# A change to a kernel

A Trainium2 kernel in Tile. Each change is traced through the code before it is run; then its result is given, and at the end why.

## The inputs

From the reference program:

~~~python
D_MODEL = 1024
BATCH = 1
SEQ = 512
DEPTH = 2
GRID_W = 64
CTX_LEN = 256
N_MIXERS = 2
N_LAYERS_NA = (DEPTH + N_MIXERS - 1) // N_MIXERS
N_LAYERS_LRU = DEPTH // N_MIXERS
N_SUBLAYERS = 3
N_MOD = 3 * N_SUBLAYERS
FFN_HIDDEN = 256 * ((8 * D_MODEL // 3 + 255) // 256)
NA_HEADS = 16
NA_HEAD_DIM = D_MODEL // NA_HEADS
NA_WIN_ROWS = 8
NA_WIN_COLS = 16
ROPE_BASE = 10000.0
ROPE_PAIRS_PER_AXIS = NA_HEAD_DIM // 4
LRU_WIDTH = 5 * D_MODEL // 4
LRU_BLOCKS = 10
LRU_BLOCK_W = LRU_WIDTH // LRU_BLOCKS
LRU_C = 8.0
CONV_W = 4
CONV_PAD_LEFT = 2
CONV_PAD_RIGHT = CONV_W - 1 - CONV_PAD_LEFT
RMS_EPS = 1e-6
FFN_RES_WEIGHT = 0.5
kernel_name = 'hybrid_natten_rglru_macaron_dit'
_drawn_inputs = setup_inputs
def setup_inputs(seed: int = 0) -> dict:
    key = jax.random.key(seed)
    ks = jax.random.split(key, 24)
    f32 = jnp.float32
    def nrm(k, shape, scale):
        return jax.random.normal(k, shape, f32) * scale
    a_pow = jax.random.uniform(ks[21], (N_LAYERS_LRU, 2, LRU_WIDTH), f32, 0.9, 0.999)
    s = a_pow ** (1.0 / LRU_C)
    return {
        'x': nrm(ks[0], (BATCH, SEQ, D_MODEL), 1.0),
        'c': nrm(ks[1], (BATCH, D_MODEL), 1.0),
        'ctx': nrm(ks[2], (BATCH, CTX_LEN, D_MODEL), 1.0),
        'c_ctx': nrm(ks[3], (D_MODEL,), 1.0),
        'ada_w': nrm(ks[4], (DEPTH, D_MODEL, N_MOD * D_MODEL), D_MODEL ** -0.5),
        'ada_b': nrm(ks[5], (DEPTH, N_MOD * D_MODEL), 0.01),
        'norm_pre': 1.0 + nrm(ks[6], (DEPTH, N_SUBLAYERS, D_MODEL), 0.05),
        'norm_post': 1.0 + nrm(ks[7], (DEPTH, N_SUBLAYERS, D_MODEL), 0.05),
        'ffn_w_gate': nrm(ks[8], (DEPTH, 2, D_MODEL, FFN_HIDDEN), D_MODEL ** -0.5),
        'ffn_w_up': nrm(ks[9], (DEPTH, 2, D_MODEL, FFN_HIDDEN), D_MODEL ** -0.5),
        'ffn_w_down': nrm(ks[10], (DEPTH, 2, FFN_HIDDEN, D_MODEL), FFN_HIDDEN ** -0.5),
        'na_w_qkv': nrm(ks[11], (N_LAYERS_NA, D_MODEL, 3 * D_MODEL), D_MODEL ** -0.5),
        'na_w_o': nrm(ks[12], (N_LAYERS_NA, D_MODEL, D_MODEL), D_MODEL ** -0.5),
        'na_rpb': nrm(ks[13], (N_LAYERS_NA, NA_HEADS, 2 * NA_WIN_ROWS - 1, 2 * NA_WIN_COLS - 1), 0.1),
        'lru_w_in': nrm(ks[14], (N_LAYERS_LRU, D_MODEL, 2 * LRU_WIDTH), D_MODEL ** -0.5),
        'lru_conv_w': nrm(ks[15], (N_LAYERS_LRU, CONV_W, LRU_WIDTH), CONV_W ** -0.5),
        'lru_conv_b': nrm(ks[16], (N_LAYERS_LRU, LRU_WIDTH), 0.01),
        'lru_w_a': nrm(ks[17], (N_LAYERS_LRU, 2, LRU_BLOCKS, LRU_BLOCK_W, LRU_BLOCK_W), LRU_BLOCK_W ** -0.5),
        'lru_b_a': nrm(ks[18], (N_LAYERS_LRU, 2, LRU_WIDTH), 0.01),
        'lru_w_x': nrm(ks[19], (N_LAYERS_LRU, 2, LRU_BLOCKS, LRU_BLOCK_W, LRU_BLOCK_W), LRU_BLOCK_W ** -0.5),
        'lru_b_x': nrm(ks[20], (N_LAYERS_LRU, 2, LRU_WIDTH), 0.01),
        'lru_lambda': jnp.log(s) - jnp.log1p(-s),
        'lru_w_o': nrm(ks[22], (N_LAYERS_LRU, LRU_WIDTH, D_MODEL), LRU_WIDTH ** -0.5),
    }
def setup_inputs(seed=0):
    import zlib
    import numpy as np
    out = dict(_drawn_inputs(seed))
    spreads = {}
    factors = {'na_rpb': 4.676, 'lru_conv_b': 8.0, 'lru_b_a': 64.0, 'lru_b_x': 46.347}
    for name, (base, spread) in spreads.items():
        noise = np.random.default_rng([zlib.crc32(name.encode()), seed]).standard_normal(out[name].shape)
        drawn = base * np.exp(spread * noise) if base else spread * noise
        out[name] = jnp.asarray(drawn.astype(out[name].dtype))
    for name, factor in factors.items():
        out[name] = (out[name] * factor).astype(out[name].dtype)
    return out
~~~

## The kernel

This version passes the check below. Parts that the changes do not touch are left out, as marked.

~~~python
import numpy as np
import concourse.bass as bass
import concourse.tile as tile
from concourse import mybir
from contextlib import ExitStack
F32 = mybir.dt.float32
F32R = mybir.dt.float32r
AF = mybir.ActivationFunctionType
ALU = mybir.AluOpType
PSUM = bass.MemoryType.PSUM
D = 1024
KT = 8
S, SC = 512, 256
NTOK = S + SC
FH = 2816
LW = 1280
NH, HD = 16, 64
NEG = -1.0e30
ROUNDS = [[(0, 0), (0, 1)], [(0, 3), (0, 4)], [(0, 2), (0, 5)], [(0, 6), (0, 7)], [(0, 8), (1, 2)],
          [(1, 0), (1, 1)], [(1, 3), (1, 4)], [(1, 5), (1, 8)], [(1, 6), (1, 7)]]
WHERE = {m: (r, 2 * j) for r, ms in enumerate(ROUNDS) for j, m in enumerate(ms)}
LRU_MANUAL = 0
class Tokens:
    def __init__(self, buf, sizes):
        self.g, self.where, o, t = [], {}, 0, 0
        for m in sizes:
            n = 128 * m
            v = buf[:, o:o + 2 * KT * n].rearrange("p (q k n) -> p q k n", q=2, k=KT)
            self.g.append(v)
            for i in range(m):
                self.where[t + i] = v[:, :, :, i * 128:(i + 1) * 128]
            o, t = o + 2 * KT * n, t + m
        self.sizes = sizes
    def tile(self, t):
        return self.where[t]
class Net:
    def __init__(self, tc, a, out, stop=None):
        self.tc, self.nc, self.a, self.out, self.stop = tc, tc.nc, a, out, stop
        self.clk, self.pend, self.units = 0.0, [], []
    def poll(self):
        while self.pend and self.pend[0][0] <= self.clk:
            self.pend.pop(0)[2]()
    def need(self, toks):
        while any(t in toks for _, t, _ in self.pend):
            self.pend.pop(0)[2]()
    def later(self, tok, lat, step, fn):
        ready = self.clk + lat
        if self.pend:
            ready = max(ready, self.pend[-1][0] + step)
        self.pend.append((ready, tok, fn))
    def ps(self, name):
        return self.psum.tile([128, 512], F32, name=name, tag="ps")
    def raw(self):
        return self.rawp.tile([128, 2048], F32, name="raw", tag="raw")
    def split(self, raw, eng="scalar"):
        nc = self.nc
        w = self.wp.tile([128, 2, 1024], F32R, name="w", tag="w")
        if eng == "scalar":
            nc.scalar.copy(w[:, 0], raw)
        else:
            nc.gpsimd.tensor_scalar(w[:, 0], raw, 1.0, 0.0, op0=ALU.mult, op1=ALU.add)
        nc.vector.tensor_sub(w[:, 1], raw, w[:, 0].bitcast(F32))
        return w
    def load_w(self, src, shape, eng="scalar"):
        raw = self.raw()
        n = int(np.prod(shape))
        self.nc.sync.dma_start(raw[:, :n].rearrange("p (a b) -> p a b", a=shape[0]), src)
        return [self.split(raw[:, i:i + 1024], eng) for i in range(0, n, 1024)]
    def mm3(self, ps, l, r, first, last):
        t = self.nc.tensor
        n = int(np.prod(ps.shape[1:]))
        self.clk += 3 * max(0.107, n / 2400.0 + 0.0025)
        t.matmul(ps, l[0], r[0], start=first, stop=False)
        t.matmul(ps, l[0], r[1], start=False, stop=False)
        t.matmul(ps, l[1], r[0], start=False, stop=last)
    def round_to(self, hi, lo, src, eng_hi="scalar"):
        nc = self.nc
        if eng_hi == "scalar":
            nc.scalar.copy(hi, src)
        elif eng_hi == "vector":
            nc.vector.tensor_copy(hi, src)
        else:
            nc.gpsimd.tensor_scalar(hi, src, 1.0, 0.0, op0=ALU.mult, op1=ALU.add)
        nc.vector.tensor_sub(lo, src, hi.bitcast(F32))
    def ada_units(self, rounds):
        nc, a = self.nc, self.a
        todo = [(r, kt) for r in rounds for kt in range(KT)]
        raws, ps = {}, {}
        def load(k):
            if k >= len(todo):
                return
            r, kt = todo[k]
            raws[k] = self.arp.tile([128, 2048], F32, name="araw", tag="araw")
            for j, (i, m) in enumerate(ROUNDS[r]):
                nc.sync.dma_start(raws[k][:, j * 1024:(j + 1) * 1024],
                                  a["ada_w"][i, kt * 128:(kt + 1) * 128, m * 1024:(m + 1) * 1024])
        def step(k):
            r, kt = todo[k]
            if kt == 0:
                ps[r] = self.ps("ada")
            for j in range(4):
                nc.tensor.matmul(ps[r][32 * j:32 * j + 32], self.ccol[:, kt], raws[k][:, j * 512:(j + 1) * 512],
                                 start=kt == 0, stop=kt == KT - 1)
            self.clk += 0.92
            load(k + self.arp_bufs)
            if kt == KT - 1:
                bb = self.adap.tile([128, 512], F32, name="bb", tag="bb")
                nc.sync.dma_start(bb, a["ada_rows"][r])
                gg = self.adap.tile([128, 512], F32, name="gg", tag="gg")
                nc.sync.dma_start(gg, a["gain_rows"][r])
                nc.vector.scalar_tensor_tensor(bb, ps[r], self.mod_c[:, r:r + 1], bb, op0=ALU.add, op1=ALU.add)
                nc.vector.scalar_tensor_tensor(gg, bb, self.mod_c[:, 9 + r:10 + r], gg, op0=ALU.mult, op1=ALU.mult)
                nc.sync.dma_start(self.mod[r], gg)
        for q in range(self.arp_bufs):
            load(q)
        return [lambda k=k: step(k) for k in range(len(todo))]
    def start(self, pool, hT):
        nc, a = self.nc, self.a
        blks, raws = {}, {}
        w0 = (a["ffn_w_gate"][0, 0], a["ffn_w_up"][0, 0])
        def load_blk(kt):
            if kt < KT:
                blks[kt] = []
                for m in range(2):
                    y = (2 * kt + m) % 6
                    b = self.yp.tile([128, KT, 128], F32, name=f"blk{m}", tag=f"y{y}")
                    nc.sync.dma_start(b, a["ada_w"][0, :, m * 1024 + kt * 128:m * 1024 + (kt + 1) * 128]
                                      .rearrange("(k p) n -> p k n", p=128))
                    blks[kt].append(b)
        def load_w(h):
            raw = self.raw()
            for g in range(2):
                nc.sync.dma_start(raw[:, g * 1024:(g + 1) * 1024].rearrange("p (k n) -> p k n", k=4),
                                  w0[g][h * 512:(h + 1) * 512, :256].rearrange("(k p) n -> p k n", p=128))
            raws[h] = raw
        def load_x(t):
            x = pool.tile([128, 1024], F32, name="x", tag="x", bufs=3)
            if t >= 4:
                nc.sync.dma_start(x, a["ctx"][0, (t - 4) * 128:(t - 3) * 128])
            else:
                nc.sync.dma_start(x, a["x"][t * 128:(t + 1) * 128])
            return x
        xT = pool.tile([128, KT, NTOK], F32, name="xT")
        def turn(t, x):
            rs = self.rstd(pool, x)
            nc.vector.tensor_scalar(x, x, rs, None, op0=ALU.mult)
            for q in range(2):
                p = self.ps("nt")
                for k in range(4):
                    nc.tensor.transpose(p[:, k * 128:(k + 1) * 128], x[:, (4 * q + k) * 128:(4 * q + k + 1) * 128], self.ident)
                dst = xT[:, 4 * q:4 * q + 4, t * 128:(t + 1) * 128]
                (nc.scalar.copy if q else nc.vector.tensor_copy)(dst, p.rearrange("p (k n) -> p k n", k=4))
        AB, Rs = {}, {}
        def mod(kt):
            ps = self.ps("ada")
            for m in range(2):
                for k in range(2):
                    for j in range(4):
                        nc.tensor.matmul(ps[32 * j:32 * j + 32, m * 128:(m + 1) * 128], self.ccol[:, 2 * j + k],
                                         blks[kt][m][:, 2 * j + k], start=k == 0, stop=k == 1)
            R = Rs[kt] = pool.tile([128, 256], F32, name="R", tag="R", bufs=2)
            nc.vector.tensor_copy(R, ps[:, :256])
            load_blk(kt + 3)
        def mod_cols(kt):
            R = Rs[kt]
            pa = self.ps("ab")
            for m in range(2):
                nc.tensor.matmul(pa[:, 2 * m:2 * m + 2], R[:, m * 128:(m + 1) * 128], self.sel, start=True, stop=True)
            ab = AB[kt] = pool.tile([128, 4], F32, name="ab", tag="ab", bufs=2)
            c = self.cols0
            nc.vector.tensor_scalar(ab[:, 0:2], pa[:, 0:2], c[:, kt:kt + 1], None, op0=ALU.add)
            nc.vector.tensor_scalar(ab[:, 2:4], pa[:, 2:4], c[:, 8 + kt:9 + kt], 1.0, op0=ALU.add, op1=ALU.add)
            nc.vector.tensor_scalar(ab[:, 2:4], ab[:, 2:4], c[:, 16 + kt:17 + kt], None, op0=ALU.mult)
        hv = self.hbuf.rearrange("p (j q k n) -> p j q k n", j=2, q=2, k=KT)
        def h_block(kt):
            ab = AB[kt]
            h = pool.tile([128, NTOK], F32, name="h0", tag="h0", bufs=1)
            for c, sl in enumerate((slice(0, S), slice(S, NTOK))):
                nc.vector.tensor_scalar(h[:, sl], xT[:, kt, sl], ab[:, 2 + c:3 + c], ab[:, c:c + 1], op0=ALU.mult, op1=ALU.add)
            self.round_to(hv[:, :, 0, kt], hv[:, :, 1, kt], h.rearrange("p (j n) -> p j n", j=2))
        acc, wt = {}, {}
        def gemm(kt):
            for g, c, j in ((0, 0, 0), (0, 0, 1), (0, 1, 0), (0, 1, 1), (1, 0, 0), (1, 0, 1)):
                if kt == 0:
                    acc[g, c, j] = self.ps("acc")
                w = wt[g, kt // 4].rearrange("p q (k n) -> p q k n", k=4)[:, :, kt % 4, c * 128:(c + 1) * 128]
                self.mm3(acc[g, c, j][:, :384], [w[:, 0], w[:, 1]], [hT.g[j][:, 0, kt], hT.g[j][:, 1, kt]],
                         kt == 0, kt == KT - 1)
        def weights(h):
            for g in range(2):
                wt[g, h] = self.split(raws[h][:, g * 1024:(g + 1) * 1024])
# ... lines 192 to 220 left out
    def fill(self):
        if self.units:
            self.units.pop(0)()
    def mod_row(self, pool, i, m, ctx, name):
        r, j = WHERE[i, m]
        t = pool.tile([128, 2, 512], F32, name=name, tag="pab", bufs=4)
        ap = self.mod[r]
        self.nc.sync.dma_start(t, bass.AP(tensor=ap.tensor, offset=ap.offset + (32 * j + ctx) * 512,
                                          ap=[[0, 128], [32 * 512, 2], [1, 512]]))
        return t.rearrange("p a b -> p (a b)")
    def rstd(self, pool, src):
        nc = self.nc
        junk = pool.tile([128, 1024], F32, name="junk", tag="junk", bufs=1)
        ms = pool.tile([128, 1], F32, name="ms", tag="ms", bufs=6)
        nc.scalar.activation(junk, src, AF.Square, scale=1.0 / 32.0, accum_out=ms)
        nc.gpsimd.tensor_scalar(ms, ms, 1e-6, None, op0=ALU.add)
        nc.gpsimd.tensor_tensor(ms, ms, self.mhalf, op=ALU.pow)
        return ms
    def mods(self, pool, res, nrm, ctx):
        return (self.mod_row(pool, res[0], 3 * res[1] + 2, ctx, "P") if res else None,
                self.mod_row(pool, nrm[0], 3 * nrm[1] + 1, ctx, "A") if nrm else None,
                self.mod_row(pool, nrm[0], 3 * nrm[1], ctx, "B") if nrm else None)
    def boundary(self, pool, res, nrm, toks, hT=None):
        nc = self.nc
        held = None
        for t in toks:
            ctx = int(t >= 4)
            if held != ctx:
                P, A, B = self.mods(pool, res, nrm, ctx)
                held = ctx
            x = pool.tile([128, 1024], F32, name="x", tag="x", bufs=3)
# ... lines 252 to 267 left out
            if nrm:
                rs = self.rstd(pool, x)
                n = pool.tile([128, 1024], F32, name="n", tag="n", bufs=2)
                nc.vector.scalar_tensor_tensor(n, x, rs, A, op0=ALU.mult, op1=ALU.mult)
                nc.gpsimd.tensor_add(n, n, B)
                def turn(t=t, n=n):
                    for q in range(2):
                        p = self.ps("nt")
                        for k in range(4):
                            nc.tensor.transpose(p[:, k * 128:(k + 1) * 128],
                                                n[:, (4 * q + k) * 128:(4 * q + k + 1) * 128], self.ident)
                        self.clk += 0.86
                        hs = hT.tile(t)[:, :, 4 * q:4 * q + 4]
                        self.round_to(hs[:, 0], hs[:, 1], p.rearrange("p (k n) -> p k n", k=4))
                self.later(t, 14.0 if res else 9.0, 5.0, turn)
    def new_hT(self, sizes):
        return Tokens(self.hbuf, sizes)
    def new_Y(self):
        return [self.yp.tile([128, 1024], F32, name=f"y{t}", tag=f"y{t}") for t in range(6)]
# ... lines 287 to 300 left out
    def up_proj(self, wts, hT, j, c):
        self.poll()
        t0 = sum(hT.sizes[:j])
        self.need(range(t0, t0 + hT.sizes[j]))
        n = 128 * hT.sizes[j]
        g = hT.g[j]
        ps = self.ps("up")
        for kt in range(KT):
            w = wts[kt // 4].rearrange("p q (k n) -> p q k n", k=4)[:, :, kt % 4, c * 128:(c + 1) * 128]
            self.mm3(ps[:, :n], [w[:, 0], w[:, 1]], [g[:, 0, kt], g[:, 1, kt]], kt == 0, kt == KT - 1)
        return ps[:, :n]
    def ffn(self, i, s, hT, halves, rounds, after, begun=None):
# ... lines 313 to 317 left out
        self.units = self.ada_units(rounds)
        wg, wu, wd = a["ffn_w_gate"][i, f], a["ffn_w_up"][i, f], a["ffn_w_down"][i, f]
        NP = FH // 256
        ht, dw = {}, {}
        acc, gw, uw = begun or (None, None, None)
        def gate_up(p, j, g, u):
            st = {}
            for c in range(2):
                ps = acc[0, c, j][:, :n] if acc and not p else self.up_proj(g, hT, j, c)
                st[c] = pool.tile([128, n], F32, name="s", tag="s", bufs=4)
                nc.scalar.activation(st[c], ps, AF.Silu)
            for c in range(2):
                ps = acc[1, c, j][:, :n] if acc and not p and not c else self.up_proj(u, hT, j, c)
                h32 = pool.tile([128, n], F32, name="h32", tag="h32", bufs=3)
                nc.vector.tensor_mul(h32, ps, st[c])
                h = ht[p, c, j] = pool.tile([128, 2, n], F32R, name="h", tag="h", bufs=6)
                self.round_to(h[:, 0], h[:, 1], h32)
        def dn(p, j):
            t0 = halves[j][0]
            self.down(lambda c, t: [ht[p, c, j][:, q, (t - t0) * 128:(t - t0 + 1) * 128] for q in range(2)],
                      dw[p], halves[j], p == 0)
        for p in range(NP):
# ... lines 340 to 342 left out
            else:
                g = self.load_w(wg[:, cols].rearrange("(k p) n -> p k n", p=128), (8, 256))
                u = self.load_w(wu[:, cols].rearrange("(k p) n -> p k n", p=128), (8, 256))
            gate_up(p, 0, g, u)
# ... lines 347 to 362 left out
    def rows_gemm(self, hT, w, cols, groups, evac):
        wts = [t for half in range(2) for t in
               self.load_w(w[half * 512:(half + 1) * 512, cols].rearrange("(k p) n -> p k n", p=128), (4, 512))]
        for toks in groups:
            ps = {}
            for k2 in range(4):
                for t in toks:
# ... lines 370 to 373 left out
                    for k in range(2):
                        kt = k2 * 2 + k
                        self.mm3(ps[t], [hT.tile(t)[:, q, kt] for q in range(2)],
# ... lines 377 to 379 left out
    def qkv(self, hT, pool, QT, KTt, V):
        nc, a = self.nc, self.a
        rope = pool.tile([128, 4, 2, 2, HD], F32, name="rope")
        nc.sync.dma_start(rope, a["rope"])
        for hb in range(2):
            for kind, dst in enumerate((QT, KTt, None)):
                def evac(t, ps, kind=kind, dst=dst, hb=hb):
# ... lines 387 to 389 left out
                    t1 = pool.tile([128, 512], F32, name="t1", tag="t1", bufs=4)
                    if t < 4:
                        t2 = pool.tile([128, 512], F32, name="t2", tag="t2", bufs=2)
# ... lines 393 to 402 left out
                    def turn():
                        p = self.ps("qt")
                        for k in range(4):
                            nc.tensor.transpose(p[:, k * 128:(k + 1) * 128], t1[:, k * 128:(k + 1) * 128], self.ident)
                        self.clk += 0.86
                        nc.scalar.copy(dst[:, 4 * hb:4 * hb + 4, t * 128:(t + 1) * 128],
                                       p.rearrange("p (k n) -> p k n", k=4))
# ... lines 410 to 412 left out
    def attention(self, pool, psum, QT, KTt, V, OT):
        nc, a = self.nc, self.a
        mask = pool.tile([128, 7, 128], F32, name="mask")
        nc.sync.dma_start(mask, a["na_mask"])
        bias = {}
        def load_bias(hp):
            for h in range(2):
                raw = pool.tile([128, 8, 48], F32, name="rpb", tag="rpb", bufs=2)
# ... lines 421 to 426 left out
                bm = bias[hp, h] = pool.tile([128, 7, 128], F32, name="bm", tag="bm", bufs=4)
# ... lines 428 to 433 left out
        def span(t):
            if t >= 4:
                return 0, 0, 0
            g0, g1 = max(0, t - 1), min(3, t + 1)
            return g0, (g1 - g0 + 1) * 128, 0 if t == 0 else 5 if t == 3 else 2
        def scores(i):
# ... lines 440 to 444 left out
            for h in range(2):
                bank = psum.tile([128, 512], F32, name="sl", tag="s", bufs=4)
# ... lines 447 to 449 left out
                psc[h] = bank[:, nl:n] if n <= 512 else psum.tile([128, 512], F32, name="sc", tag="s", bufs=4)[:, :256]
            for h in range(2):
                nc.tensor.matmul(psc[h], q[h], KTt[64 * h:64 * h + 64, hp, 512:768], start=True, stop=True)
            st = pool.tile([128, 12], F32, name="st", tag="st", bufs=4)
            P = Ps[i] = [pool.tile([128, 640], F32, name="P", tag="P", bufs=4) for h in range(2)]
            sb = {}
            for h in range(2 if nl else 0):
                sb[h] = pool.tile([128, 384], F32, name="sb", tag="sb", bufs=3)[:, :nl]
                nc.vector.tensor_tensor_reduce(
                    out=sb[h], in0=psl[h], in1=bias[hp, h][:, bo:bo + nl // 128].rearrange("p g n -> p (g n)"),
                    scale=1.0, scalar=NEG, op0=ALU.add, op1=ALU.max, accum_out=st[:, h:h + 1])
            for h in range(2):
                nc.vector.reduce_max(st[:, 2 + h:3 + h], psc[h], axis=mybir.AxisListType.X)
            if nl:
                nc.vector.tensor_max(st[:, 2:4], st[:, 0:2], st[:, 2:4])
            nc.vector.tensor_scalar(st[:, 4:6], st[:, 2:4], -1.0, None, op0=ALU.mult)
            for h in range(2):
                if nl:
                    nc.scalar.activation(P[h][:, :nl], sb[h], AF.Exp, bias=st[:, 4 + h:5 + h], accum_out=st[:, 6 + h:7 + h])
                nc.scalar.activation(P[h][:, nl:n], psc[h], AF.Exp, bias=st[:, 4 + h:5 + h], accum_out=st[:, 8 + h:9 + h])
            if nl:
                nc.vector.tensor_add(st[:, 8:10], st[:, 6:8], st[:, 8:10])
            nc.vector.reciprocal(st[:, 10:12], st[:, 8:10])
            Ds[i] = []
            for h in range(2):
                dg = pool.tile([128, 128], F32, name="dg", tag="dg", bufs=4)
                nc.vector.tensor_scalar(dg, self.ident, st[:, 10 + h:11 + h], None, op0=ALU.mult)
                Ds[i].append(dg)
        def probs(i):
            hp, t = units[i]
            nl = span(t)[1]
            nb = nl // 128
            PT = PTs[i] = pool.tile([128, 2, 640], F32, name="PT", tag="PT", bufs=2)
            for h in range(2 if nl else 0):
                pp = psum.tile([128, 512], F32, name="ptl", tag="pt", bufs=3)
                for b in range(nb):
                    nc.tensor.matmul(pp[:, b * 128:(b + 1) * 128], Ps[i][h][:, b * 128:(b + 1) * 128], Ds[i][h], start=True, stop=True)
                nc.scalar.copy(PT[:, h, :nl], pp[:, :nl])
            pp = psum.tile([128, 2, 256], F32, name="ptc", tag="pt", bufs=3)
            for h in range(2):
                for b in range(2):
                    nc.tensor.matmul(pp[:, h, b * 128:(b + 1) * 128], Ps[i][h][:, nl + b * 128:nl + (b + 1) * 128], Ds[i][h],
                                     start=True, stop=True)
            nc.vector.tensor_copy(PT[:, :, nl:nl + 256], pp)
        def values(i):
            hp, t = units[i]
            g0, nl, _ = span(t)
            blocks = list(range(g0, g0 + nl // 128)) + [4, 5]
            o = psum.tile([128, 512], F32, name="o", tag="o", bufs=1)[:, :128]
            for bi, kb in enumerate(blocks):
                for h in range(2):
                    nc.tensor.matmul(o[64 * h:64 * h + 64], V[kb][:, (2 * hp + h) * 64:(2 * hp + h + 1) * 64],
                                     PTs[i][:, h, bi * 128:(bi + 1) * 128], start=bi == 0, stop=bi == len(blocks) - 1)
            ot = OT.tile(t)[:, :, hp]
            self.round_to(ot[:, 0], ot[:, 1], o)
        load_bias(0)
        for i in range(len(units) + 2):
            if i < len(units):
                hp, t = units[i]
                if t == 2 and hp < 7:
                    load_bias(hp + 1)
                scores(i)
            if 0 <= i - 2:
                values(i - 2)
            if 0 <= i - 1 < len(units):
                probs(i - 1)
    def attn_out(self, OT, after):
        self.Y = self.new_Y()
        for j, toks in enumerate(((0, 1, 2), (3, 4, 5))):
            for h in range(2):
                def evac(t, ps, h=h):
                    self.nc.scalar.copy(self.Y[t][:, h * 512:(h + 1) * 512], ps)
                self.rows_gemm(OT, self.a["na_w_o"][0], slice(h * 512, (h + 1) * 512), (toks,), evac)
            after(j)
    def lru_params(self, pool):
        nc, a = self.nc, self.a
        pc = pool.tile([128, 110], F32, name="lru_cols")
        nc.sync.dma_start(pc, a["lru_cols"])
        hb = pool.tile([128, 40], F32, name="lru_hb")
        nc.vector.tensor_scalar(hb, pc[:, 50:90], 0.5, None, op0=ALU.mult)
        lam = pc[:, 90:110]
        e = pool.tile([128, 20], F32, name="lru_e")
        s = pool.tile([128, 20], F32, name="lru_s")
        s2 = pool.tile([128, 20], F32, name="lru_s2")
        acc = pool.tile([128, 20], F32, name="lru_acc")
        ch = pool.tile([128, 20], F32, name="lru_ch")
        nc.scalar.activation(e, lam, AF.Abs)
        nc.scalar.activation(e, e, AF.Exp, scale=-1.0)
        nc.vector.tensor_scalar(s, e, 2.0, None, op0=ALU.add)
        nc.vector.reciprocal(s, s)
        nc.vector.tensor_mul(s, s, e)
        nc.vector.tensor_mul(s2, s, s)
        nc.vector.memset(acc, 1.0 / 17.0)
        for k in (15, 13, 11, 9, 7, 5, 3, 1):
            nc.vector.tensor_mul(acc, acc, s2)
            nc.vector.tensor_scalar(acc, acc, 1.0 / k, None, op0=ALU.add)
        nc.vector.tensor_mul(acc, acc, s)
        nc.vector.tensor_scalar(ch, lam, -1.0, 0.0, op0=ALU.mult, op1=ALU.max)
        nc.vector.tensor_scalar(acc, acc, 2.0, None, op0=ALU.mult)
        nc.vector.tensor_add(ch, ch, acc)
        nc.vector.tensor_scalar(ch, ch, -4.0, None, op0=ALU.mult)
        return pc, hb, ch
    def lru(self, hT, pool, pool2, sub):
        nc, a = self.nc, self.a
        pc, hb, ch = self.lru_params(pool)
        with ExitStack() as st:
            og = self.lru_scan(hT, pool, pool2, sub(st, "lru3"), pc, hb, ch)
        pool2 = sub(self.lru_st, "og")
        ps = {}
        wo = {}
        def w_out(p):
            wo[p] = self.load_w(a["lru_w_o"][0, p * 256:(p + 1) * 256].rearrange("(k p) n -> p k n", p=128), (2, 1024))
            for c in range(2):
                o = pool2.tile([128, 2, 512], F32R, name="og", tag="og", bufs=4)
                self.round_to(o[:, 0], o[:, 1], og[p, c])
                og[p, c] = o
        def out(p, t):
            for h in range(2):
                if p == 0:
                    ps[t, h] = self.ps("wo")
                for c in range(2):
                    self.mm3(ps[t, h], [og[p, c][:, q, t * 128:(t + 1) * 128] for q in range(2)],
                             [wo[p][c][:, q, h * 512:(h + 1) * 512] for q in range(2)], p == c == 0, p == 4 and c == 1)
        for p in range(3):
            w_out(p)
            for t in range(4):
                out(p, t)
        w_out(3)
        w_out(4)
        for t in range(4):
            out(3, t)
            out(4, t)
        self.Y = self.new_Y()
        for t in range(4):
            nc.scalar.copy(self.Y[t][:, :512], ps[t, 0])
            nc.vector.tensor_copy(self.Y[t][:, 512:], ps[t, 1])
    def lru_scan(self, hT, pool, pool2, pool3, pc, hb, ch):
        nc, a = self.nc, self.a
        w_in = a["lru_w_in"][0]
        NU = 771
        LAT, CTX = slice(0, 512), slice(515, 771)
        K1, K3 = float(np.sqrt(2.0 / np.pi)), 0.044715
        nat = lambda x: x.rearrange("p (r g c) -> p g r c", r=8, g=4)
        grp = lambda x: x.rearrange("p (g r c) -> p g r c", g=4, r=8)
        Ub = [pool.tile([128, 774], F32, name=f"U{c}") for c in range(2)]
        for U in Ub:
            for z in (slice(0, 2), slice(514, 517), slice(773, 774)):
                nc.vector.memset(U[:, z], 0.0)
        us, G, og = {}, {}, {}
        def w_cols(o):
            return self.load_w(w_in[:, o:o + 256].rearrange("(k p) n -> p k n", p=128), (8, 256), "pool")
        def rec(p, c, wr):
            return [self.up_proj(wr, hT, j, c) for j in range(2)]
        def conv(p, c, ps):
            blk = 2 * p + c
            U = Ub[c]
            nc.scalar.copy(nat(U[:, 2:514]), grp(ps[0]))
            nc.scalar.copy(U[:, 517:773], ps[1])
            u = pool.tile([128, NU], F32, name="u", tag="u", bufs=4)
            nc.scalar.activation(u, U[:, 0:NU], AF.Identity, bias=pc[:, 40 + blk:41 + blk], scale=pc[:, blk:blk + 1])
            for tap in range(1, 4):
                nc.vector.scalar_tensor_tensor(u, U[:, tap:tap + NU], pc[:, tap * 10 + blk:tap * 10 + blk + 1], u,
                                               op0=ALU.mult, op1=ALU.add)
            us[p, c] = [u]
        def rounded(p, c):
            ur = pool.tile([128, 2, NU], F32R, name="ur", tag="ur", bufs=2)
            self.round_to(ur[:, 0], ur[:, 1], us[p, c][0])
            us[p, c].append(ur)
        def gate(p, c, wg):
            ps = self.up_proj(wg, hT, 0, c)
            z2 = pool2.tile([128, 512], F32, name="z2", tag="z2", bufs=5)
            nc.scalar.activation(z2, ps, AF.Square)
            nc.vector.scalar_tensor_tensor(z2, z2, 1.0 / K3, ps, op0=ALU.add, op1=ALU.mult)
            nc.scalar.activation(z2, z2, AF.Tanh, scale=K3 * K1)
            nc.vector.scalar_tensor_tensor(z2, z2, 1.0, ps, op0=ALU.add, op1=ALU.mult)
            G[p, c] = z2
        def gate_weights(p):
            raw = self.raw()
            rv = raw[:, :1024].rearrange("p (g d c n) -> p g d c n", g=2, d=2, c=2)
            for g, nm in enumerate(("lru_w_a", "lru_w_x")):
                for d in range(2):
                    nc.sync.dma_start(rv[:, g, d], a[nm][0, d, 2 * p:2 * p + 2].rearrange("c k n -> k c n"))
            return self.split(raw[:, :1024], "pool")
        def gates(p, c, wax, T4):
            u, ur = us[p, c]
            blk = 2 * p + c
            for d in range(2):
                for g in range(2):
                    T = T4[g][:, c, d]
                    k = ((g * 2 + d) * 2 + c) * 128
                    col = (g * 2 + d) * 10 + blk
                    for sl, m in ((LAT, 512), (CTX, 256)):
                        self.poll()
                        ps = self.ps("gt")[:, :m]
                        self.mm3(ps, [wax[:, q, k:k + 128] for q in range(2)], [ur[:, q, sl] for q in range(2)], True, True)
                        nc.scalar.activation(T[:, sl], ps, AF.Tanh, scale=0.5, bias=hb[:, col:col + 1])
        def decay(p, c, T4, A4):
            u = us[p, c][0]
            for d in range(2):
                cc = ch[:, d * 10 + 2 * p + c:d * 10 + 2 * p + c + 1]
                A, th, ti = A4[:, c, d], T4[0][:, c, d], T4[1][:, c, d]
                nc.scalar.activation(A, th, AF.Exp, scale=cc, bias=cc)
                nc.scalar.activation(th, th, AF.Tanh, scale=cc, bias=cc)
                sq = pool3.tile([128, NU], F32, name="sq", tag="sq", bufs=2)
                nc.gpsimd.tensor_mul(sq, A, A)
                nc.vector.scalar_tensor_tensor(th, sq, 1.0, th, op0=ALU.add, op1=ALU.mult)
                nc.vector.scalar_tensor_tensor(ti, ti, 1.0, u, op0=ALU.add, op1=ALU.mult)
        def root(p):
            flat = T4[0].rearrange("p c d n -> p (c d n)")
            nc.scalar.activation(flat, flat, AF.Sqrt, scale=-0.25)
        def scan(p):
            Y = self.yp.tile([128, 1024], F32, name=f"og{p}", tag=f"y{p}")
            def times(e, c, d):
                e.tensor_mul(T4[1][:, c, d], T4[1][:, c, d], T4[0][:, c, d])
            def run(c, d):
                A, s, b = A4[:, c, d], T4[0][:, c, d], T4[1][:, c, d]
                if d == 0:
                    nc.vector.tensor_tensor_scan(s[:, CTX], A[:, CTX], b[:, CTX], 0.0, op0=ALU.mult, op1=ALU.add)
                    nc.vector.tensor_tensor_scan(s[:, LAT], A[:, LAT], b[:, LAT], s[:, 770:771], op0=ALU.mult, op1=ALU.add)
                else:
                    nc.vector.tensor_tensor_scan(s[:, 770:514:-1], A[:, 770:514:-1], b[:, 770:514:-1], 0.0,
                                                 op0=ALU.mult, op1=ALU.add)
                    nc.vector.tensor_tensor_scan(s[:, 511::-1], A[:, 511::-1], b[:, 511::-1], s[:, 515:516],
                                                 op0=ALU.mult, op1=ALU.add)
            def both(c):
                og[p, c] = Y[:, c * 512:(c + 1) * 512]
                nc.gpsimd.tensor_add(grp(og[p, c]), nat(T4[0][:, c, 0, LAT]), nat(T4[0][:, c, 1, LAT]))
            times(nc.gpsimd, 0, 0)
            times(nc.vector, 0, 1)
            times(nc.gpsimd, 1, 0)
            run(0, 1)
            run(0, 0)
            both(0)
            times(nc.vector, 1, 1)
            run(1, 1)
            run(1, 0)
            both(1)
            gated(p, 0)
            gated(p, 1)
        def gated(p, c):
            nc.vector.scalar_tensor_tensor(og[p, c], og[p, c], 0.5, G[p, c], op0=ALU.mult, op1=ALU.mult)
        Ys = {}
        T4 = [pool3.tile([128, 2, 2, NU], F32, name=f"T{g}") for g in range(2)]
        A4 = pool3.tile([128, 2, 2, NU], F32, name="A4")
        for T in T4:
            nc.vector.memset(T[:, :, :, 512:515], 0.0)
        with ExitStack() as st:
            if LRU_MANUAL:
                st.enter_context(self.tc.manual_schedule(engines={mybir.EngineType.Activation, mybir.EngineType.DVE, mybir.EngineType.Pool}))
            wr = w_cols(LW)
            for c in range(2):
                conv(0, c, rec(0, c, wr))
                rounded(0, c)
            wg = w_cols(0)
            gate(0, 0, wg)
            wax = gate_weights(0)
            wr = w_cols(LW + 256)
            gate(0, 1, wg)
            for p in range(5):
                if p < 4:
                    r0 = rec(p + 1, 0, wr)
                if p:
                    scan(p - 1)
                if p < 4:
                    conv(p + 1, 0, r0)
                    wg = w_cols((p + 1) * 256)
                gates(p, 0, wax, T4)
                if p < 4:
                    rounded(p + 1, 0)
                decay(p, 0, T4, A4)
                if p < 4:
                    conv(p + 1, 1, rec(p + 1, 1, wr))
                gates(p, 1, wax, T4)
                if p < 4:
                    rounded(p + 1, 1)
                decay(p, 1, T4, A4)
                if p < 4:
                    gate(p + 1, 0, wg)
                    wax = gate_weights(p + 1)
                root(p)
                if p < 3:
                    wr = w_cols(LW + (p + 2) * 256)
                if p < 4:
                    gate(p + 1, 1, wg)
            scan(4)
        return og
    def build(self):
        nc, tc, a = self.nc, self.tc, self.a
        self.x_saved = set()
        self.mod = nc.dram_tensor("mod_rows", (9, 128, 512), F32, kind="Internal").ap()
        self.xs = nc.dram_tensor("x_rows", (NTOK, D), F32, kind="Internal").ap()
        H6 = ((0, 1, 2), (3, 4, 5))
        H4 = ((0, 1), (2, 3))
        with ExitStack() as es:
            es.enter_context(tc.manual_schedule(engines={mybir.EngineType.PE}))
            def sub(stack, name, **k):
                k.setdefault("bufs", 1)
                return stack.enter_context(tc.tile_pool(name=name, reuse_waits="tile", **k))
            cst = sub(es, "const")
            self.yp = sub(es, "y")
            self.hbuf = sub(es, "hT").tile([128, 2 * KT * NTOK], F32R, name="hT")
            self.rawp = sub(es, "raw", bufs=2)
            self.ccol = cst.tile([128, KT, 32], F32, name="ccol")
            nc.sync.dma_start(self.ccol, a["c_cols"])
            nc.scalar.activation(self.ccol, self.ccol, AF.Silu)
            self.ident = cst.tile([128, 128], F32, name="ident")
            nc.sync.dma_start(self.ident, a["ident"])
            self.mod_c = cst.tile([128, 18], F32, name="mod_c")
            nc.sync.dma_start(self.mod_c, a["mod_c"])
            self.cols0 = cst.tile([128, 24], F32, name="cols0")
            nc.sync.dma_start(self.cols0, a["ada0_cols"])
            self.sel = cst.tile([128, 2], F32, name="sel")
            nc.sync.dma_start(self.sel, a["sel"])
            self.mhalf = cst.tile([128, 1], F32, name="mhalf")
            nc.vector.memset(self.mhalf, -0.5)
            def ffn_pools(st):
                self.psum = sub(st, "ps", bufs=8, space=PSUM)
                self.fp = sub(st, "ffn")
                self.wp = sub(st, "w", bufs=6)
                self.adap = sub(st, "ada")
                self.arp_bufs = 1
                self.arp = sub(st, "araw", bufs=1)
                with ExitStack() as st0:
                    yield st0
                self.bp = sub(st, "bnd")
                yield
            def run(n, res, nrm, halves, body, sizes=(3, 3)):
                hT = self.new_hT(sizes)
                stop = self.stop == n
                body(lambda j: self.boundary(self.bp, res, None if stop else nrm, [t for t in halves[j] if not stop or t < 4], hT))
                return hT, stop
            with ExitStack() as st:
                pools = ffn_pools(st)
                hT = self.new_hT((3, 3))
                begun = self.start(sub(next(pools), "start"), hT)
                next(pools)
                old = hT
                hT, stop = run(0, (0, 0), (0, 1), H6, lambda after: self.ffn(0, 0, old, H6, [1, 2, 3], after, begun))
                if stop:
                    return
            with ExitStack() as st:
                qk = sub(st, "qk")
                QT = qk.tile([128, 8, NTOK], F32, name="QT")
                KTt = qk.tile([128, 8, NTOK], F32, name="KT")
                V = [self.yp.tile([128, 1024], F32, name=f"v{t}", tag=f"y{t}") for t in range(6)]
                with ExitStack() as st2:
                    self.psum = sub(st2, "ps", bufs=8, space=PSUM)
                    self.wp = sub(st2, "w", bufs=5)
                    pool = sub(st2, "rope")
                    self.qkv(hT, pool, QT, KTt, V)
                    self.need(("qk",))
                OT = self.new_hT((3, 3))
                with ExitStack() as st2:
                    psum = sub(st2, "pa", space=PSUM)
                    pool = sub(st2, "att")
                    self.attention(pool, psum, QT, KTt, V, OT)
            with ExitStack() as st:
                list(ffn_pools(st))
                hT, stop = run(1, (0, 1), (0, 2), H6, lambda after: self.attn_out(OT, after))
                if stop:
                    return
                h2 = hT
                hT, stop = run(2, (0, 2), (1, 0), H6, lambda after: self.ffn(0, 2, h2, H6, [4, 5], after))
                if stop:
                    return
                h3 = hT
                hT, stop = run(3, (1, 0), (1, 1), H6, lambda after: self.ffn(1, 0, h3, H6, [6, 7, 8], after), (4, 2))
                if stop:
                    return
            with ExitStack() as st:
                self.psum = sub(st, "ps", bufs=8, space=PSUM)
                self.wp = sub(st, "w", bufs=5)
                self.lru_st = st
                pool2 = sub(st, "lru2")
                self.lru(hT, sub(st, "lru"), pool2, sub)
            with ExitStack() as st:
                list(ffn_pools(st))
                def post(after):
                    after(0)
                    after(1)
                hT, stop = run(4, (1, 1), (1, 2), H4, post, (2, 2))
                if stop:
                    return
                h5 = hT
                run(5, (1, 2), None, H4, lambda after: self.ffn(1, 2, h5, H4, [], after))
_WEIGHTS = ["ctx", "ada_w", "ffn_w_gate", "ffn_w_up", "ffn_w_down", "na_w_qkv", "na_w_o", "lru_w_in", "lru_w_a",
            "lru_w_x", "lru_w_o"]
def _arrays(inp):
    f = np.float32
    o = {n: np.ascontiguousarray(inp[n]) for n in _WEIGHTS}
    o["x"] = np.asarray(inp["x"]).reshape(8, 4, 16, D).transpose(1, 0, 2, 3).reshape(S, D)
    cc = np.zeros((128, KT, 32), f)
    cc[:, :, 0] = np.asarray(inp["c"]).reshape(KT, 128).T
    cc[:, :, 1] = np.asarray(inp["c_ctx"]).reshape(KT, 128).T
    o["c_cols"] = cc
    ada_b, pre, post = (np.asarray(inp[n]) for n in ("ada_b", "norm_pre", "norm_post"))
    ar, gr, mc = np.zeros((9, 128, 512), f), np.ones((9, 128, 512), f), np.zeros((128, 18), f)
    mc[:, 9:] = 1.0
    for r, ms in enumerate(ROUNDS):
        for j, (i, m) in enumerate(ms):
            for h in range(2):
                q = 32 * (2 * j + h)
                ar[r, q:q + 2] = ada_b[i, m * 1024 + h * 512:m * 1024 + (h + 1) * 512]
                if m % 3 == 1:
                    gr[r, q:q + 2] = pre[i, m // 3, h * 512:(h + 1) * 512]
                    mc[q:q + 2, r] = 1.0
                elif m % 3 == 2:
                    gr[r, q:q + 2] = post[i, m // 3, h * 512:(h + 1) * 512]
                    mc[q:q + 2, 9 + r] = 1.0 if m == 5 else 0.5
    o["ada_rows"], o["gain_rows"], o["mod_c"] = ar, gr, mc
    o["ada0_cols"] = np.ascontiguousarray(np.concatenate([ada_b[0, :2048].reshape(16, 128), pre[0, 0].reshape(8, 128)]).T)
    sel = np.zeros((128, 2), f)
    sel[0::32, 0] = sel[1::32, 1] = 1.0
    o["sel"] = sel
    o["ident"] = np.eye(128, dtype=f)
    t = np.arange(S)
    inv = np.power(f(10000.0), -np.arange(16, dtype=f) / f(16.0)).astype(f)
    ang = np.concatenate([(t // 64).astype(f)[:, None] * inv, (t % 64).astype(f)[:, None] * inv], -1)
    cos, sin = np.cos(ang).astype(f), np.sin(ang).astype(f)
    tab = np.stack([np.concatenate([cos, cos], -1), np.concatenate([-sin, sin], -1)])
    tab = tab.reshape(2, 8, 4, 16, HD).transpose(1, 3, 2, 0, 4).reshape(128, 4, 1, 2, HD)
    o["rope"] = np.ascontiguousarray(np.concatenate([tab * f(0.125), tab], 2))
    mask = np.zeros((8, 16, 7, 8, 16), f)
    for b, (G, g) in enumerate(((0, 0), (0, 1), (1, 0), (1, 1), (1, 2), (3, 2), (3, 3))):
        col = 16 * G + np.arange(16)
        st = np.clip(col - 8, 0, 48)
        kc = 16 * g + np.arange(16)
        ok = (kc[None] >= st[:, None]) & (kc[None] < st[:, None] + 16)
        mask[:, :, b] = np.where(ok, f(0), f(NEG))[None, :, None, :]
    o["na_mask"] = mask.reshape(128, 7, 128)
    o["rpb"] = np.pad(np.asarray(inp["na_rpb"])[0, :, ::-1, ::-1], ((0, 0), (0, 0), (16, 17)))
    cw, cb, ba, bx, lam = (np.asarray(inp[n]) for n in ("lru_conv_w", "lru_conv_b", "lru_b_a", "lru_b_x", "lru_lambda"))
    rows = np.concatenate([v[0].reshape(-1, 128) for v in (cw, cb, ba, bx, lam)])
    o["lru_cols"] = np.ascontiguousarray(rows.T)
    return o
def kernel(**inputs):
    import concourse.bacc as bacc
    from concourse.bass_utils import run_bass_kernel_spmd
    nc = bacc.Bacc("TRN2", target_bir_lowering=False, num_devices=1, dynamic_dma_scratch_size=256)
    arrays, aps = {}, {}
    for name, v in _arrays(inputs).items():
        v = np.ascontiguousarray(v)
        arrays["in_" + name] = v
        aps[name] = nc.dram_tensor("in_" + name, v.shape, mybir.dt.from_np(v.dtype), kind="ExternalInput").ap()
    out = nc.dram_tensor("out_0", (S, D), F32, kind="ExternalOutput").ap()
    with tile.TileContext(nc) as tc:
        Net(tc, aps, out).build()
    r = run_bass_kernel_spmd(nc, [arrays], core_ids=[0])
    y = r.results[0]["out_0"].reshape(4, 8, 16, D).transpose(1, 0, 2, 3)
    return np.ascontiguousarray(y).reshape(1, S, D)
~~~

## The check

Each version is built for the chip and then run in the instruction-level simulator with its race detector on. The run must end, and the outputs must be finite and agree with the reference within bounds. A version can fail by a data race, a semaphore race, a deadlock, NaN or inf, wrong values, a read of memory that it has not written, or a refusal by the build. The simulator fills memory that was never written with NaN and refuses most reads of bytes that still belong to an earlier tile. Tile gives a tile its slot at its first write; tiles of one tag take their slots in the order in which the code first writes them, while other ready work may be reordered; a deadlock over slots is found when the kernel is built.

## Change 1, to the kernel above

~~~diff
--- before.py
+++ after.py
@@ -19,7 +19,6 @@
 ROUNDS = [[(0, 0), (0, 1)], [(0, 3), (0, 4)], [(0, 2), (0, 5)], [(0, 6), (0, 7)], [(0, 8), (1, 2)],
           [(1, 0), (1, 1)], [(1, 3), (1, 4)], [(1, 5), (1, 8)], [(1, 6), (1, 7)]]
 WHERE = {m: (r, 2 * j) for r, ms in enumerate(ROUNDS) for j, m in enumerate(ms)}
-LRU_MANUAL = 0
 class Tokens:
     def __init__(self, buf, sizes):
         self.g, self.where, o, t = [], {}, 0, 0
@@ -554,13 +553,12 @@
         pc, hb, ch = self.lru_params(pool)
         with ExitStack() as st:
             og = self.lru_scan(hT, pool, pool2, sub(st, "lru3"), pc, hb, ch)
-        pool2 = sub(self.lru_st, "og")
         ps = {}
         wo = {}
         def w_out(p):
             wo[p] = self.load_w(a["lru_w_o"][0, p * 256:(p + 1) * 256].rearrange("(k p) n -> p k n", p=128), (2, 1024))
             for c in range(2):
-                o = pool2.tile([128, 2, 512], F32R, name="og", tag="og", bufs=4)
+                o = pool2.tile([128, 2, 512], F32R, name="og", tag="og", bufs=3)
                 self.round_to(o[:, 0], o[:, 1], og[p, c])
                 og[p, c] = o
         def out(p, t):
@@ -617,7 +615,7 @@
             us[p, c].append(ur)
         def gate(p, c, wg):
             ps = self.up_proj(wg, hT, 0, c)
-            z2 = pool2.tile([128, 512], F32, name="z2", tag="z2", bufs=5)
+            z2 = pool2.tile([128, 512], F32, name="z2", tag="z2", bufs=4)
             nc.scalar.activation(z2, ps, AF.Square)
             nc.vector.scalar_tensor_tensor(z2, z2, 1.0 / K3, ps, op0=ALU.add, op1=ALU.mult)
             nc.scalar.activation(z2, z2, AF.Tanh, scale=K3 * K1)
@@ -693,45 +691,42 @@
         A4 = pool3.tile([128, 2, 2, NU], F32, name="A4")
         for T in T4:
             nc.vector.memset(T[:, :, :, 512:515], 0.0)
-        with ExitStack() as st:
-            if LRU_MANUAL:
-                st.enter_context(self.tc.manual_schedule(engines={mybir.EngineType.Activation, mybir.EngineType.DVE, mybir.EngineType.Pool}))
-            wr = w_cols(LW)
-            for c in range(2):
-                conv(0, c, rec(0, c, wr))
-                rounded(0, c)
-            wg = w_cols(0)
-            gate(0, 0, wg)
-            wax = gate_weights(0)
-            wr = w_cols(LW + 256)
-            gate(0, 1, wg)
-            for p in range(5):
-                if p < 4:
-                    r0 = rec(p + 1, 0, wr)
-                if p:
-                    scan(p - 1)
-                if p < 4:
-                    conv(p + 1, 0, r0)
-                    wg = w_cols((p + 1) * 256)
-                gates(p, 0, wax, T4)
-                if p < 4:
-                    rounded(p + 1, 0)
-                decay(p, 0, T4, A4)
-                if p < 4:
-                    conv(p + 1, 1, rec(p + 1, 1, wr))
-                gates(p, 1, wax, T4)
-                if p < 4:
-                    rounded(p + 1, 1)
-                decay(p, 1, T4, A4)
-                if p < 4:
-                    gate(p + 1, 0, wg)
-                    wax = gate_weights(p + 1)
-                root(p)
-                if p < 3:
-                    wr = w_cols(LW + (p + 2) * 256)
-                if p < 4:
-                    gate(p + 1, 1, wg)
-            scan(4)
+        wr = w_cols(LW)
+        for c in range(2):
+            conv(0, c, rec(0, c, wr))
+            rounded(0, c)
+        wg = w_cols(0)
+        gate(0, 0, wg)
+        wax = gate_weights(0)
+        wr = w_cols(LW + 256)
+        gate(0, 1, wg)
+        for p in range(5):
+            if p < 4:
+                r0 = rec(p + 1, 0, wr)
+            if p:
+                scan(p - 1)
+            if p < 4:
+                conv(p + 1, 0, r0)
+                wg = w_cols((p + 1) * 256)
+            gates(p, 0, wax, T4)
+            if p < 4:
+                rounded(p + 1, 0)
+            decay(p, 0, T4, A4)
+            if p < 4:
+                conv(p + 1, 1, rec(p + 1, 1, wr))
+            gates(p, 1, wax, T4)
+            if p < 4:
+                rounded(p + 1, 1)
+            decay(p, 1, T4, A4)
+            if p < 4:
+                gate(p + 1, 0, wg)
+                wax = gate_weights(p + 1)
+            root(p)
+            if p < 3:
+                wr = w_cols(LW + (p + 2) * 256)
+            if p < 4:
+                gate(p + 1, 1, wg)
+        scan(4)
         return og
     def build(self):
         nc, tc, a = self.nc, self.tc, self.a
@@ -818,7 +813,7 @@
                     return
             with ExitStack() as st:
                 self.psum = sub(st, "ps", bufs=8, space=PSUM)
-                self.wp = sub(st, "w", bufs=5)
+                self.wp = sub(st, "w", bufs=4)
                 self.lru_st = st
                 pool2 = sub(st, "lru2")
                 self.lru(hT, sub(st, "lru"), pool2, sub)
~~~

### Trace

1. The diff, hunk by hunk.
   - `LRU_MANUAL = 0` goes.
   - In `lru`, the line `pool2 = sub(self.lru_st, "og")` goes, so tag "og" now lives in pool "lru2". Its `bufs` falls from 4 to 3.
   - In `gate`, tag "z2" falls from 5 slots to 4.
   - In `lru_scan`, the `ExitStack` and the `if LRU_MANUAL:` line go, and the body is dedented.
   - In `build`, `self.wp` for the LRU phase falls from 5 slots to 4 (tag "w").

2. Removed flag and dedent. `LRU_MANUAL` was 0, so `st.enter_context(...)` never ran, and the printed code names it nowhere else. The calls in the loop stand in the same order. `self.lru_st = st` stays set but unused. Nothing is altered in the instruction stream.

3. Does the new place of tag "og" overflow SBUF? Pool "lru2" is open together with "lru3" during the scan. Bytes per partition, padded to 32:
   - Lasting pools: const 1792, y 24576, hT 49152, raw 16384, which is 91904.
   - LRU: w 4 × 8192 = 32768. lru2 is z2 4 × 2048 + og 3 × 4096 = 20480.
   - Pool "lru": 448 + 160 + 480 + 2 × 3104 + 4 × 3104 + 2 × 6176 = 32064.
   - lru3: 3 × 12352 + 2 × 3104 = 43264.
   - Sum: 220480, against 218432 before.

   The SBUF page gives 224 KiB = 229376 active bytes, and the kernel asks for `dynamic_dma_scratch_size=256`. The margin is 8640 bytes even with those 256 removed. The unchanged ffn phase needs at least 91904 + 29184 (ffn) + 49152 (w) + 4096 + 8192 + 41152 (bnd) = 223680 from printed tiles alone, which is more. Space holds.

4. Do four "z2" slots suffice? Writes come in the order (0,0), (0,1), then (1,0), (1,1) at the end of trip p=0. Trip p=1 calls `scan(0)`, whose `gated(0, 0)` and `gated(0, 1)` are the last readers of the first two. Only afterwards does `gate(2, 0)` write the fifth tile. The middle trip p=2 repeats this: `scan(1)` frees two before `gate(3, 0)`. In p=4 no gate is written. At most four are alive, and each reuse waits on readers earlier in the code.

5. Tag "w" with four slots in the scan. Tiles in order: 1,2 `wr`; 3,4 `wg`; 5 `wax`; 6,7 next `wr`; 8,9 `wg`; 10 `wax`; 11,12 `wr`. PE is under `manual_schedule(engines={mybir.EngineType.PE})`, so its order is that of the code: rec00, rec01, gate00, gate01, rec10, gates00, rec11, gates01, gate10, gate11, rec20.
   - Tiles 5 and 6 take the slots of 1 and 2, free after rec01.
   - Tile 7 needs 3 or 4 released, that is gate01. This is a reader later in the code than the write of 7. Is it a cycle? gate01 reads 3 and 4 only, and 7 is first read by rec10, after gate01 on PE. No cycle.
   - Tile 8 has a free slot once gate01 is done. Tile 9 waits for rec11, which reads 6 and 7. Tile 9 is first read at gate10, later on PE.
   - Tile 10 takes the other slot of rec11. Tile 11 waits for gates01 (tile 5).
   - Tile 12 waits for gate11 (tiles 8, 9) and is first read at rec20, later still.

6. Could the stalled split of tile 9 or 12 block what frees its slot through Pool or Vector? Suppose both ran in code order. The split of 9 stands before `gates(0, 0)`. To reach rec11, PE needs the `ur` tiles of block 0 (rounded earlier) and PSUM banks emptied by ScalarE Tanh into T4, whose previous readers in `scan` also stand earlier. Neither needs a later Pool or Vector instruction. For tile 12, gate11's matmuls need 8, 9, hT and a bank. gate10's bank has a reader on Vector in `gate(1, 0)`, placed before the split of 12. The scan loop therefore advances, only with more stalls.

7. Tag "w" in the output part. Each `w_out(p)` makes `(2, 1024)` = 2 tiles. At `w_out(3)` and `w_out(4)` four are alive, exactly four slots, once `out(2, t)` has finished for all t. Those matmuls precede `out(3, 0)`. This fits with nothing spare.

8. Tag "og" with three slots. Each `w_out(p)` first-writes two tiles `o`, by `self.round_to(o[:, 0], o[:, 1], og[p, c])`, and then `og[p, c] = o`.
   - p=0: o1, o2. Readers are `out(0, 0..3)`.
   - p=1: o3 takes the third slot. o4 waits for o1, released by `out(0, 3)`, and is first read by `out(1, 0)`, later on PE. This proceeds.
   - p=2: o5 and o6 wait for p=0 and p=1 tiles, all of whose readers precede `out(2, 0)`. This proceeds.

9. The last group differs: `w_out(3)` and `w_out(4)` come back to back, then `for t in range(4): out(3, t); out(4, t)`. Tiles: o7 = og[3,0], o8 = og[3,1], o9 = og[4,0], o10 = og[4,1]. After `out(2, 3)` all earlier tiles are free, so o7, o8 and o9 fill the three slots. What frees a slot for o10?
   - o7 and o8 are read with `t * 128:(t + 1) * 128` for every t, last in `out(3, 3)`.
   - o9 is read last in `out(4, 3)`.
   - o10 is first read in `out(4, 0)`, where `c` = 1.

   PE order is out(3,0), out(4,0), out(3,1), out(4,1), and so on to out(4,3). The first write of o10 waits for `out(3, 3)` at the earliest. `out(3, 3)` stands behind `out(4, 0)` in the fixed PE order, and `out(4, 0)` waits for o10. That is a closed cycle.

10. Can any freedom open the cycle? The manual schedule is entered on `es`, around the whole of `build`, so PE cannot take `out(3, 1)` ahead of `out(4, 0)`. Tiles of one tag are first written in code order, and exchanging o9 and o10 would not help, since `out(4, 0)` reads both. The four tiles are four distinct allocations of one tag. The "z2" slots belong to another tag and lend nothing. Four slots held exactly these four.

11. Weighing. Space, "z2", and tag "w" in both parts close with an order that advances. The "og" group needs four tiles alive at once and has three slots, on every schedule, and the slot allocation meets this while the kernel is built, before any value exists. The forecast is a deadlock over the slots of "og" at the write of og[4,1].

Verdict before the run: it deadlocks (chance of passing: 4 in 100).

### Result

The version deadlocked.

~~~text
DeadlockException: Deadlock detected!
Tile A_19648 (needed by I-19649, InstDMACopy from kernel.py::227) is waiting for a slot of tag 'pab' of pool 'bnd' (bufs=4); all of that tag's slots are held by A_19606, B_19608, P_19604, P_19646.
Tile x_19670 (needed by I-19671, InstDMACopy from kernel.py::252) is waiting for a slot of tag 'x' (without tag= or offset=, a tile's tag is its name) of pool 'bnd' (bufs=3); all of that tag's slots are held by x_19610, x_19628, x_19652.
Tile og_19469 (needed by I-19470, InstTensorCopy from kernel.py::78) is waiting for a slot of tag 'og' (without tag= or offset=, a tile's tag is its name) of pool 'lru2' (bufs=3); all of that tag's slots are held by og_19452, og_19455, og_19466.
Tile raw_19852 (needed by I-19853, InstDMACopy from kernel.py::66) is waiting for a slot of tag 'raw' (without tag= or offset=, a tile's tag is its name) of pool 'raw' (bufs=2); all of that tag's slots are held by raw_19694, raw_19702.
If the tiles on a line above must be live at the same time, raise bufs= for their tag or give some of them another tag.
  line 890, in kernel: with tile.TileContext(nc) as tc:
~~~

## Trying a fix

Step 9 found it: og_19469, waiting on tag 'og' of pool 'lru2' (bufs=3), is its o10, and og_19452, og_19455, og_19466 are o7, o8, o9. A repair must let PE reach `out(3, 3)` before `out(4, 0)`. Reordering the loops does so while keeping three slots.

~~~diff
--- before.py
+++ after.py
@@ -577,4 +577,5 @@
         for t in range(4):
             out(3, t)
+        for t in range(4):
             out(4, t)
         self.Y = self.new_Y()
~~~

All of `out(3, t)` needs only o7 and o8, so they are released before `out(4, 0)` first needs o10. Each `ps[t, h]` keeps its bank and its order of p, and no pool grows. Tag "w" keeps exactly four tiles for p=3 and p=4. The remaining risk is a fault in the scan's tighter slots or a later phase that the deadlock hid; steps 4 to 7 make that unlikely. Chance of passing: 91 in 100.

The patched version passed the check.

The run confirms that three "og" slots suffice once `out(3, 3)` precedes `out(4, 0)`, and that the other cuts pass with it in the simulator, though the patched version was not run on a chip. The patch cures the fault and keeps the whole change. It gives up the interleaving of p=3 and p=4. "A repair must let PE reach `out(3, 3)` before `out(4, 0)`" is too strict: a fourth slot would also break the cycle.

## Why change 1 failed

The deciding rule comes from the slot rules stated with the check and from the message: a tile waits at its first write until a slot of its tag is released. A wait deadlocks when that release depends on an instruction which the fixed engine order places behind a reader of the waiting tile.

In the kernel before the change, `bufs=4` on "og", in a pool of its own, gave each of the four tiles of p=3 and p=4 a slot, so the interleaved loop was safe.

On a chip. The build stops while the instructions are being ordered, so no program exists and nothing reaches a chip.

The trace in hindsight. The forecast was right. Step 9 decided it, counting four live "og" tiles against three slots, with step 10 closing the escape through PE order. The byte sums recount: 220480 for the LRU phase, 218432 before, 223680 for the printed ffn tiles. The patched version keeps "z2" at 4 slots, "w" at 4 and "og" in "lru2" with 3, and it passed. That settles the doubts of steps 4 to 7, and step 3's on space. Step 11's "on every schedule" holds for the interleaved loop as written: with p=3 finished first, three slots are enough.

To carry over. When a change lowers `bufs` of a tag, count the tiles of that tag alive at the widest point, above all where producer calls are batched ahead of an interleaved consumer loop on an engine with fixed order. Here the interleaved loop over p=3 and p=4 needed four. The same two `w_out` calls manage with three once the loop finishes p=3 first, because the fourth tile's wait then ends before its first reader.
